# A change to a kernel

A Trainium2 kernel in Tile. Each change is traced through the code before it is run; then its result is given, and at the end why.

## The inputs

From the reference program:

~~~python
D_MODEL = 1024
BATCH = 1
SEQ = 1024
DEPTH = 1
GRID_W = 64
CTX_LEN = 256
RET_HEADS = 8
RET_DK = 64
RET_DV = 64
RET_W = RET_HEADS * RET_DK
RET_VW = RET_HEADS * RET_DV
RET_CHUNK = 128
NA_HEADS = 8
NA_DH = 64
NA_W = NA_HEADS * NA_DH
NA_WIN_H = 8
NA_WIN_W = 16
D_FF = 4 * D_MODEL
ROPE_BASE = 10000.0
EPS = 1e-6
NEG_INF = -1e30
IN_COLS = 2 * RET_W + 2 * RET_VW + 3 * NA_W + 2 * D_MODEL
SPLIT_AT = (RET_W, 2 * RET_W, 2 * RET_W + RET_VW, 2 * RET_W + 2 * RET_VW,
            2 * RET_W + 2 * RET_VW + NA_W, 2 * RET_W + 2 * RET_VW + 2 * NA_W,
            2 * RET_W + 2 * RET_VW + 3 * NA_W)
kernel_name = 'hybrid_retention_natten_dit_block'
_drawn_inputs = setup_inputs
def setup_inputs(seed: int = 0) -> dict:
    key = jax.random.key(seed)
    ks = jax.random.split(key, 18)
    def nrm(k, shape, s):
        return jax.random.normal(k, shape, jnp.float32) * s
    base_logit = jnp.asarray(np.log(2.0 ** (5 + np.arange(RET_HEADS)) - 1.0), jnp.float32)
    return {
        'x': nrm(ks[0], (BATCH, SEQ, D_MODEL), 1.0),
        'c': nrm(ks[1], (BATCH, D_MODEL), 1.0),
        'ctx': nrm(ks[2], (BATCH, CTX_LEN, D_MODEL), 1.0),
        'c_ctx': nrm(ks[3], (D_MODEL,), 1.0),
        'w_ada': nrm(ks[4], (DEPTH, D_MODEL, 6 * D_MODEL), 0.5 * D_MODEL ** -0.5),
        'b_ada': nrm(ks[5], (DEPTH, 6 * D_MODEL), 0.02),
        'norm_pre_mix': 1.0 + nrm(ks[6], (DEPTH, D_MODEL), 0.02),
        'norm_post_mix': 1.0 + nrm(ks[7], (DEPTH, D_MODEL), 0.02),
        'norm_pre_ffn': 1.0 + nrm(ks[8], (DEPTH, D_MODEL), 0.02),
        'norm_post_ffn': 1.0 + nrm(ks[9], (DEPTH, D_MODEL), 0.02),
        'w_in': nrm(ks[10], (DEPTH, D_MODEL, IN_COLS), D_MODEL ** -0.5),
        'ret_decay_logit': base_logit[None, None, :] + nrm(ks[11], (DEPTH, 2, RET_HEADS), 0.05),
        'w_ret_out': nrm(ks[12], (DEPTH, RET_VW, D_MODEL), RET_VW ** -0.5),
        'na_rpb': nrm(ks[13], (DEPTH, NA_HEADS, 2 * NA_WIN_H - 1, 2 * NA_WIN_W - 1), 0.02),
        'w_na_out': nrm(ks[14], (DEPTH, NA_W, D_MODEL), NA_W ** -0.5),
        'w_o': nrm(ks[15], (DEPTH, D_MODEL, D_MODEL), D_MODEL ** -0.5),
        'w_ff1': nrm(ks[16], (DEPTH, D_MODEL, D_FF), D_MODEL ** -0.5),
        'w_ff2': nrm(ks[17], (DEPTH, D_FF, D_MODEL), D_FF ** -0.5),
    }
def setup_inputs(seed=0):
    import zlib
    import numpy as np
    out = dict(_drawn_inputs(seed))
    spreads = {}
    factors = {'norm_pre_mix': 4.958,
     'norm_post_mix': 22.74,
     'norm_pre_ffn': 30.889,
     'norm_post_ffn': 32.518,
     'na_rpb': 30.199}
    for name, (base, spread) in spreads.items():
        noise = np.random.default_rng([zlib.crc32(name.encode()), seed]).standard_normal(out[name].shape)
        drawn = base * np.exp(spread * noise) if base else spread * noise
        out[name] = __import__('jax').numpy.asarray(drawn.astype(out[name].dtype))
    for name, factor in factors.items():
        out[name] = (out[name] * factor).astype(out[name].dtype)
    return out
~~~

## The kernel

This version passes the check below. Parts that the changes do not touch are left out, as marked.

~~~python
import itertools
from contextlib import ExitStack, nullcontext
import numpy as np
import concourse.bass as bass
import concourse.tile as tile
from concourse import mybir
from concourse.masks import make_identity
from concourse._compat import with_exitstack
F32 = mybir.dt.float32
F32R = mybir.dt.float32r
AF = mybir.ActivationFunctionType
ALU = mybir.AluOpType
I32 = mybir.dt.int32
PSUM = bass.MemoryType.PSUM
DRAM = bass.MemoryType.DRAM
D = 1024
N = 1024
NCTX = 256
H = 8
DH = 64
EPS = 1e-6
CH = 256
NC = N // CH
NEG = -1e30
NGB = 12
WO_AT = [7, 9, 11, 12]
GATE_AT = [-1 if i < 7 else round((i - 7) * 31 / (31 - 7)) for i in range(32)]
NA_AT = [-1, -1, 1, 2, 4, 5, 6, 7, 8, 10, 12, 14, 15, 15, 15, 15]
C_PD = 0
C_ND = 512
C_WI = 1024
C_WJ = 1280
C_SEL = 1284
C_BLK = 1286
C_MASK = 1288
C_COS = 2184
C_SIN = 3208
C_END = 4232
def shape_constants():
# ... lines 40 to 75 left out
    t[:, C_COS:C_COS + N] = np.tile(np.cos(ang).T, (4, 1))
    t[:, C_SIN:C_SIN + N] = np.tile(np.sin(ang).T, (4, 1))
    return t
@with_exitstack
def block_kernel(ctx: ExitStack, tc: tile.TileContext, x, c, ctx_in, c_ctx, w_ada, b_ada, n_pre_mix, n_post_mix,
# ... lines 81 to 83 left out
    class Pools:
        def __init__(self, stack, name, tags=(), side="left"):
            self.stack, self.name, self.side, self.pools = stack, name, side, {}
            for tag in tags:
                self.of(tag)
        def of(self, tag):
            if tag not in self.pools:
                self.pools[tag] = self.stack.enter_context(
                    tc.tile_pool(name=f"{self.name}_{tag}", bufs=1, side=self.side, reuse_waits="tile"))
            return self.pools[tag]
        def tile(self, shape, dt, name, tag=None, bufs=1):
            return self.of(tag or name).tile(shape, dt, name=name, tag=tag or name, bufs=bufs)
    def pool(stack, name, _, side="left", tags=()):
        return Pools(stack, name, tags, side)
    def behind(ins):
        return nullcontext() if ins is None else tc.issue_after(ins.ins)
    def bcast_rows(ap, n):
        return bass.AP(tensor=ap.tensor, offset=ap.offset, ap=[[0, 128], [1, n]])
    const = ctx.enter_context(tc.tile_pool(name="const", bufs=1))
    sbig, spre = ExitStack(), ExitStack()
    pre = pool(spre, "pre", 1, side="right", tags=("row",))
    def row():
        return pre.tile([128, N], F32, name="row", tag="row", bufs=3)
    big = pool(sbig, "big", 2, side="right", tags=("big0", "big1"))
    dram = ctx.enter_context(tc.tile_pool(name="dram", bufs=1, space=DRAM))
    ps = ctx.enter_context(tc.tile_pool(name="ps", bufs=1, space=PSUM))
    banks = {"mm": 2, "sloc": 2, "sctx": 1, "pt": 2, "po": 1}
    turn = itertools.cycle(("mm", "sloc", "mm", "sloc", "sctx"))
    def psum(tag):
        return ps.tile([128, 512], F32, name=tag, tag=tag, bufs=banks[tag])
    def acc():
        return psum(next(turn))
    ident = const.tile([128, 128], F32, name="ident")
    make_identity(nc, ident)
    small = const.tile([128, C_MASK - C_WI], F32, name="small")
# ... lines 119 to 122 left out
    def scratch(name, n, shape):
        return [dram.tile(shape, F32, name=f"{name}{k}") for k in range(n)]
# ... lines 125 to 130 left out
    ck_na = dram.tile([512, NCTX], F32, name="ck_na")
    toep = dram.tile([16 * 8, 8, 16, 24], F32, name="toep")
    toep1 = dram.tile([8, H, 31, 24], F32, name="toep1")
    grow = scratch("grow", 2, [1, D])
    arow = dram.tile([1, 4 * D], F32, name="arow")
    def split(hi_out, lo_out, src, hi_eng=None, lo_eng=None):
        first = (hi_eng or a.copy)(hi_out, src)
        (lo_eng or v).tensor_tensor(lo_out, src, hi_out.bitcast(F32), op=ALU.subtract)
        return first
    class Weights:
        def __init__(self, stack, name, raw, hi, lo, raw_pool=None, side="left"):
            self.pools = itertools.cycle([pool(stack, name, 1, side=side, tags=("raw", "hi", "lo"))] if isinstance(stack, ExitStack) else stack)
            self.bufs, self.name = (raw, hi, lo), name
            self.raw_pool = raw_pool or next(self.pools)
        def raw(self, k, n):
            return self.raw_pool.tile([128, k, n], F32, name=f"{self.name}raw", tag="raw", bufs=self.bufs[0])
        def load(self, src, k, n, lo_eng=None, halves=False, parts=1):
# ... lines 148 to 150 left out
            hi = p_.tile([128, k, n], F32R, name=f"{self.name}hi", tag="hi", bufs=self.bufs[1])
            lo = p_.tile([128, k, n], F32R, name=f"{self.name}lo", tag="lo", bufs=self.bufs[2])
            if halves:
                rv_ = raw[:].rearrange("p k (h two d) -> p two k h d", two=2, d=32)
                for s in range(2):
                    hv, lv = (t[:, :, s * 128:(s + 1) * 128].rearrange("p k (h d) -> p k h d", d=32) for t in (hi, lo))
                    split(hv, lv, rv_[:, s], lo_eng=lo_eng)
            else:
                for s in range(parts):
                    ks = slice(s * k // parts, (s + 1) * k // parts)
                    split(hi[:, ks], lo[:, ks], raw[:, ks], lo_eng=lo_eng)
            return hi, lo
    def mm3(ps, ks, l, r):
        for k in range(ks):
            lh, ll = l(0, k), l(1, k)
            rh, rl = r(0, k), r(1, k)
            pe.matmul(ps, lh, rh, start=(k == 0), stop=False)
            pe.matmul(ps, lh, rl, start=False, stop=False)
            pe.matmul(ps, ll, rh, start=False, stop=(k == ks - 1))
    chain = []
    def rsqrt(p, va, n, tag):
        it = p.tile([128, n], I32, name="it", tag=tag + "_i", bufs=2)
        v.tensor_scalar(it[:], va.bitcast(I32), 1, None, ALU.logical_shift_right)
        v.tensor_scalar(it[:], it[:], -1.0, 1597463007.0, ALU.mult, ALU.add)
        r = p.tile([128, n], F32, name="r", tag=tag + "_r", bufs=2)
        t = p.tile([128, n], F32, name="t", tag=tag + "_t", bufs=1)
        src = it[:].bitcast(F32)
        for _ in range(3):
# ... lines 179 to 184 left out
    def rstd_of(p, ss, n, tag):
        va = p.tile([128, n], F32, name="va", tag=tag + "_va", bufs=2)
        v.tensor_scalar(va[:], ss, 1.0 / D, EPS, ALU.mult, ALU.add)
        return rsqrt(p, va[:], n, tag)
    one = const.tile([128, 1], F32, name="one")
    v.memset(one[:], 1.0)
    oner = const.tile([128, 1], F32R, name="oner")
    v.tensor_copy(oner[:], one[:])
    vt = const.tile([128, 96], F32, name="vt")
    cs = const.tile([128, 8, 32], F32, name="cs")
    s1 = const.tile([128, 8, 2], F32, name="s1")
    b1 = const.tile([128, 8, 2], F32, name="b1")
    s2 = const.tile([128, 8], F32, name="s2")
    b2 = const.tile([128, 8], F32, name="b2")
    smid = ExitStack()
    mid = pool(smid, "mid", 1)
    lg = mid.tile([128, 2, H], F32, name="lg")
    lgs = mid.tile([128, H], F32, name="lgs")
    gch = mid.tile([128, H], F32, name="gch")
    kwt = mid.tile([128, H, 2, 2], F32, name="kwt")
    s0 = mid.tile([128, H, DH], F32, name="s0")
# ... lines 206 to 208 left out
    ctk = midc.tile([128, H, NCTX], F32R, name="ctk")
    ctv = midc.tile([128, 2, 512], F32, name="ctv")
    with ExitStack() as st:
        hT = [big.tile([128, 2, 8, 512], F32R, name="hT", tag=f"big{k}") for k in range(2)]
        hcp = pool(st, "hcp", 1)
        hc = hcp.tile([128, 2, 8, NCTX], F32R, name="hc")
        wp = Weights(st, "win", 3, 2, 2, side="right")
        def load_in(c0, **kw):
            return wp.load(w_in[0, :, c0:c0 + 256], 8, 256, **kw)
        sa = st.enter_context(ExitStack())
        pa = pool(sa, "pa", 1)
        def columns(pa, srcs, out):
            n = sum(src.shape[0] for src in srcs) // 128
            rows = pa.tile([n, 128], F32, name="rows", tag=f"rows{n}", bufs=1)
            r0 = 0
            for src in srcs:
                r1 = r0 + src.shape[0] // 128
                sy.dma_start(rows[r0:r1, :], src.rearrange("(k p) -> k p", p=128))
                r0 = r1
            pt0 = psum("pt")
            pe.transpose(pt0[:, :n], rows[:, :], ident[:n, :n])
            v.tensor_copy(out, pt0[:, :n])
        def loaded(src, t0, t1, tiles, after=None):
            for t in range(t0, t1):
                xt = row() if len(tiles) < 3 and src is x else pa.tile([128, D], F32, name="xt", tag="xt", bufs=7)
                with behind(after):
                    sy.dma_start(xt[:], src[0, t * 128:(t + 1) * 128, :])
                tiles.append(xt)
        def normed(tiles):
            n = len(tiles)
            ss = pa.tile([128, n], F32, name="ss", tag=f"ss{n}", bufs=2)
            for t, xt in enumerate(tiles):
                a.activation(hc[:, 1, 4:8, :].rearrange("p k n -> p (k n)"), xt[:], AF.Square, accum_out=ss[:, t:t + 1])
            r = rstd_of(pa, ss[:], n, f"x{n}")
            for t, xt in enumerate(tiles):
                v.tensor_scalar(xt[:], xt[:], r[:, t:t + 1], None, ALU.mult)
        xs, cxs, loads = [], [], []
        loaded(x, 0, 1, xs)
        columns(pa, (c[0], c_ctx, b_ada[0], n_pre_mix[0]), vt[:, 0:72])
        sy.dma_start(small[:], tab[:, C_WI:C_MASK])
        sg = pa.tile([128, 16], F32, name="sg")
# ... lines 250 to 253 left out
        def modulated(xs, f, hi, lo, m, lo_eng):
            w = len(xs) * 128
            pt = psum("pt")
            for t, xt in enumerate(xs):
                pe.transpose(pt[:, t * 128:(t + 1) * 128], xt[:, f * 128:(f + 1) * 128], ident[:])
            a.activation(hi, pt[:, :w], AF.Identity, bias=b1[:, f, m:m + 1], scale=s1[:, f, m:m + 1])
            hh = pa.tile([128, 512], F32, name="hh", tag="hh", bufs=2)
            v.tensor_scalar(hh[:, :w], pt[:, :w], s1[:, f, m:m + 1], b1[:, f, m:m + 1], ALU.mult, ALU.add)
            lo_eng.tensor_tensor(lo, hh[:, :w], hi.bitcast(F32), op=ALU.subtract)
        pcol = psum("po")[:, 0:32].rearrange("p (b m) -> p b m", m=2)
        def ada_first(p):
            ap_ = acc()
            k0, k1 = 2 * p, 2 * p + 2
            for j in range(2):
# ... lines 268 to 272 left out
                ev = prb.tile([128, 256], F32, name="ev", tag="kw", bufs=2)
# ... lines 274 to 301 left out
        def feature_major(w, lhs, half, to_ctx=False):
            p = acc()[:, :NCTX if to_ctx else 512]
            r = (lambda s, k: hc[:, s, k, :]) if to_ctx else (lambda s, k: hT[half][:, s, k, :])
            mm3(p[:], 8, lambda s, k: lhs(w[s], k), r)
            return p
        def token_major(w, t, to_ctx=False):
            p = acc()[:, :256]
            l = (lambda s, k: hc[:, s, k, t * 128:(t + 1) * 128]) if to_ctx else \
                (lambda s, k: hT[t // 4][:, s, k, (t % 4) * 128:(t % 4 + 1) * 128])
            mm3(p[:], 8, l, lambda s, k: w[s][:, k, :])
            return p
        def fm_lat(w, ch, dst, p_, scale=1.0, silu=False, blocks=False):
            for f in range(2):
                stg = row()
                for half in range(2):
                    p = feature_major(w, lambda t, k: t[:, k, f * 128:(f + 1) * 128], half)
                    so = stg[:, half * 512:(half + 1) * 512]
                    if blocks:
                        so = stg[:].rearrange("p (b r c) -> p r b c", r=16, b=8)[:, half * 8:(half + 1) * 8]
                        a.activation(so, p[:].rearrange("p (r b c) -> p r b c", r=8, b=8), AF.Copy, scale=scale)
                    elif silu:
                        sgm = prb.tile([128, 512], F32, name="sgm", tag="kw", bufs=2)
                        a.activation(sgm[:], p[:], AF.Sigmoid)
                        v.tensor_tensor(so, p[:], sgm[:], op=ALU.mult)
                    else:
                        a.activation(so, p[:], AF.Copy, scale=scale)
                sy.dma_start(dst[ch * 2 + f][:], stg[:])
        def fm_ctx(w, r0, p_):
            for f in range(2):
                p = feature_major(w, lambda t, k: t[:, k, f * 128:(f + 1) * 128], 0, True)
                stc = p_.tile([128, NCTX], F32, name="stc", tag="stc", bufs=2)
                a.copy(stc[:], p[:])
                sy.dma_start(ck_na[r0 + f * 128:r0 + (f + 1) * 128, :], stc[:])
        columns(pa, (n_pre_ffn[0], n_post_mix[0], n_post_ffn[0]), vt[:, 72:96])
        sa.close()
        pb = pool(st, "pb", 1)
        def ada_rest(n):
            ev = pb.tile([128, 512], F32, name="ev", tag="ev", bufs=1)
            for kb in range(2):
                w = wp.raw(4, 512)
                sy.dma_start(w[:], w_ada[0, kb * 512:(kb + 1) * 512, n * 512:(n + 1) * 512].rearrange("(k p) n -> p k n", p=128))
                for k in range(4):
                    s_ = cs[:, kb * 4 + k, 0:1]
                    if kb + k == 0:
                        v.tensor_scalar(ev[:], w[:, k, :], s_, None, ALU.mult)
                    else:
                        v.scalar_tensor_tensor(ev[:], w[:, k, :], s_, ev[:], ALU.mult, ALU.add)
            es = prb.tile([128, 2, 512], F32R, name="es", tag="kw", bufs=2)
            split(es[:, 0], es[:, 1], ev[:], lo_eng=g)
            pc = psum("po")[0:1, :]
            pe.matmul(pc, oner[:], es[:, 0], start=True, stop=False)
            pe.matmul(pc, oner[:], es[:, 1], start=False, stop=True)
            er = pb.tile([128, 512], F32, name="er", tag="ev", bufs=1)[0:1]
            a.copy(er, pc)
            sy.dma_start(arow[0:1, (n - 4) * 512:(n - 3) * 512], er)
            if n == 11:
                acol = pb.tile([128, 32], F32, name="acol")
# ... lines 359 to 369 left out
        z = pb.tile([128, 16], F32, name="z")
        sy.dma_start(z[:], bcast_rows(decay_logit, 16))
        zt = [pb.tile([128, 16], F32, name=f"zt{k}") for k in range(4)]
# ... lines 373 to 385 left out
        lgf = lg[:].rearrange("p d h -> p (d h)")
        v.tensor_tensor(lgf, z[:], zt[3][:], op=ALU.subtract)
        v.tensor_copy(lgs[0:64, :], lg[0:64, 0, :])
        v.tensor_copy(lgs[64:128, :], lg[64:128, 1, :])
# ... lines 390 to 395 left out
        zp = pre.tile([H, 31, 31], F32, name="zp", tag="row", bufs=3)
# ... lines 397 to 402 left out
        cos = pb.tile([128, N], F32, name="cos")
        sin = pb.tile([128, N], F32, name="sin")
# ... lines 405 to 407 left out
        def plain_fm(c0, dst, **kw):
            for ch in range(2):
                fm_lat(load_in(c0 + ch * 256), ch, dst, pb, **kw)
                ada_rest(adas.pop(0))
        def values(c0, dst, ctx_dst):
            for ch in range(2):
                w = load_in(c0 + ch * 256)
                for t in range(2):
                    p = token_major(w, t, True)
                    v.tensor_copy(ctx_dst[:, t, ch * 256:(ch + 1) * 256], p[:])
                stg = pb.tile([128, 8, 256], F32, name="stv", tag="stv", bufs=1)
                for t in range(8):
                    p = token_major(w, t)
                    a.copy(stg[:, t, :], p[:])
                sy.dma_start(dst[ch][:].rearrange("(t p) f -> p t f", p=128), stg[:])
        def roped(c0, dst, ctx_dst=None):
            for ch in range(2):
# ... lines 425 to 432 left out
                for half in range(2):
                    pa_ = feature_major(w, lambda t, k: t[:, k, 0:128], half)
                    pb_ = feature_major(w, lambda t, k: t[:, k, 128:256], half)
                    hs = slice(half * 512, (half + 1) * 512)
                    t13, t24 = (prb.tile([128, 2, 512], F32, name="tp", tag="kw", bufs=2) for _ in range(2))
# ... lines 438 to 441 left out
                    v.tensor_tensor(t4, pb_[:], cos[:, hs], op=ALU.mult)
                    g.tensor_tensor(o1[:, hs], t1, t2, op=ALU.subtract)
                    g.tensor_tensor(o2[:, hs], t3, t4, op=ALU.add)
                ada_rest(adas.pop(0))
# ... lines 446 to 450 left out
        craw = pb.tile([128, H, NCTX], F32, name="craw", tag="stv", bufs=1)
# ... lines 452 to 455 left out
        a.copy(ctf, cf)
        v.tensor_tensor(ctf[64:128], cf[64:128], ctf[64:128].bitcast(F32), op=ALU.subtract)
        plain_fm(2048, q_na, scale=0.125, blocks=True)
        crk = pb.tile([128, 2, 512], F32, name="crk")
        crv = pb.tile([128, 2, 512], F32, name="crv")
        roped(512, k_ret, crk)
        values(1024, v_ret, crv)
        for h in range(H):
            kw = pb.tile([128, 2, 2, DH], F32, name="kw", tag="kw", bufs=2)
# ... lines 465 to 475 left out
    def branch(p_, src, row, parts):
        yh = p_.tile([128, 4, N], F32R, name="yh", tag="yh", bufs=1)
        yl = p_.tile([128, 4, N], F32R, name="yl", tag="yl", bufs=1)
        for k, hs in itertools.product(range(len(src)), parts):
            yr = row(hs.stop - hs.start)
            last = sy.dma_start(yr[:], src[k][:, hs])
            split(yh[:, k, hs], yl[:, k, hs], yr[:])
        return yh, yl, last
    def ret_finish(p_, ob, va, done):
        r16 = rsqrt(p_, va[:].rearrange("p t h -> p (t h)"), 16, "h")
        ex = p_.tile([128, 8, 2, DH], F32, name="ex", tag="ex", bufs=1)
        mark = a.copy(ex[:].rearrange("p t h e -> p (t h) e"), r16[:].unsqueeze(2).broadcast_to([128, 16, DH]))
        for half in range(2):
            pt = psum("pt")
            for t in range(4):
                pe.transpose(pt[:, t * 128:(t + 1) * 128], ex[:, half * 4 + t].rearrange("p h e -> p (h e)"), ident[:])
            hs = slice(half * 512, (half + 1) * 512)
            v.tensor_tensor(ob[:, hs], ob[:, hs], pt[:], op=ALU.mult)
            done(ob, hs)
        return mark
    sy_ = ExitStack()
    with ExitStack() as sm:
        def load_twice(dst, src):
            for r in range(2):
                last = sy.dma_start(dst[r * 64:(r + 1) * 64, :], src)
            return last
        with ExitStack() as sn:
            wg = Weights(sn, "wg", 2, 2, 2, side="right")
            pn = pool(sn, "pn", 1)
            mask = pn.tile([128, 896], F32, name="mask")
# ... lines 506 to 508 left out
            for hp in range(4):
                vl = pn.tile([128, 8, 128], F32, name="vl", tag="vl", bufs=2)
# ... lines 511 to 513 left out
                for h in (2 * hp, 2 * hp + 1):
                    tt = pn.tile([128, 16, 24], F32, name="tt", tag="tt", bufs=2)
# ... lines 516 to 518 left out
                    for tag, c0, b0, nb in (("tb0", 384, 1, 2), ("tb", 0, 0, 3), ("tb7", 640, 0, 2)):
                        tb = pn.tile([128, nb * 128], F32, name="tb", tag=tag, bufs=2)
# ... lines 521 to 526 left out
                for hf in range(2):
                    for h, tbs, qs, ks in heads:
                        src = slice((h % 2) * 64, (h % 2 + 1) * 64), slice(hf * 512, (hf + 1) * 512)
                        kf = pn.tile([128, 512], F32, name="kf", tag="qf", bufs=4)
                        qf = pn.tile([128, 512], F32, name="qf", tag="qf", bufs=4)
                        load_twice(kf, k_na[hp][src])
                        load_twice(qf, q_na[hp][src])
                        qh = pn.tile([128, 512], F32R, name="qh", tag="qh", bufs=4)
                        ql = pn.tile([128, 512], F32R, name="ql", tag="ql", bufs=4)
                        kk = pn.tile([128, 512], F32R, name="kk", tag="kk", bufs=4)
                        a.copy(kk[:], kf[:])
                        v.tensor_tensor(kk[64:128], kf[64:128], kk[64:128].bitcast(F32), op=ALU.subtract)
                        split(qh[:], ql[:], qf[:])
                        qs.append((qh, ql))
                        ks.append(kk)
                yt = pn.tile([128, N], F32, name="yt", tag="yt", bufs=1)
                for cb in range(8):
                    if cb % 4 == 0:
                        po = psum("po")
                    k0 = max(cb - 1, 0)
                    nb = min(cb + 1, 7) - k0 + 1
                    nk = nb * 128
                    cuts = [(b // 4, b % 4, n) for b, n in ([(k0, 4 - k0), (4, k0 + nb - 4)] if k0 < 4 < k0 + nb else [(k0, nb)])]
                    sc = psum("sctx")
                    pr = []
                    for e, (h, tbs, qs, ks) in enumerate(heads):
                        sl = psum("sloc")
                        q_ = [q[:, (cb % 4) * 128:(cb % 4 + 1) * 128] for q in qs[cb // 4]]
                        tb = tbs[0 if cb == 0 else (2 if cb == 7 else 1)]
                        for s in range(2):
                            pe.matmul(sc[:, e * 256:(e + 1) * 256], q_[s], ctk[:, h, :], start=(s == 0), stop=(s == 1))
# ... lines 558 to 562 left out
                        mc = pn.tile([128, 4], F32, name="mc", tag="mc", bufs=6)
                        p_ = pn.tile([128, 640], F32, name="p_", tag="p", bufs=4)
# ... lines 565 to 574 left out
                    for e in range(2):
# ... lines 576 to 578 left out
                        pl = pn.tile([128, 384], F32, name="pl", tag="pl", bufs=3)
# ... lines 580 to 586 left out
                    pcs = pn.tile([128, 512], F32, name="pcs", tag="pcs", bufs=2)
                    a.copy(pcs[:], ptc[:])
                    o_ = (cb % 4) * 128
                    for t in range(nb + 2):
                        for e in range(2):
                            h = 2 * hp + e
                            if t < nb:
                                l, r = vl[:, k0 + t, e * 64:(e + 1) * 64], pls[e][:, t * 128:(t + 1) * 128]
                            else:
                                l = ctv[:, t - nb, h * 64:(h + 1) * 64]
                                r = pcs[:, (e * 2 + t - nb) * 128:(e * 2 + t - nb + 1) * 128]
                            last = pe.matmul(po[e * 64:(e + 1) * 64, o_:o_ + 128], l, r, start=(t == 0), stop=(t == nb + 1))
                    steps.append(last)
                    if cb % 4 == 3:
                        yv = yt[:].rearrange("p (r b c) -> p b r c", r=16, b=8)[:, cb - 3:cb + 1]
                        v.tensor_copy(yv, po[:].rearrange("p (b r c) -> p b r c", b=4, r=16))
                sy.dma_start(y_na[hp][:], yt[:])
            unit = 0
            for f, halves in [(f, (0, 1)) for f in range(NGB)] + [(f, (h,)) for h in range(2) for f in range(NGB, 16)]:
                w = wg.load(w_in[0, :, 3584 + f * 128:3584 + (f + 1) * 128], 8, 128, lo_eng=g)
                for half in halves:
                    hs = slice(half * 512, (half + 1) * 512)
                    stg = pn.tile([128, 512], F32, name="stg", tag="stg", bufs=3)
                    p = psum("mm")
                    at = GATE_AT[unit]
                    unit += 1
                    with behind(steps[at] if at >= 0 else None):
                        mm3(p[:], 8, lambda s, k: w[s][:, k, :], lambda s, k: hT[half][:, s, k, :])
                    a.copy(stg[:], p[:])
                    g.dma_start(gates[f * 2 + half][:], stg[:])
# ... lines 617 to 620 left out
        with ExitStack() as sr:
# ... lines 622 to 624 left out
            pnt = pr_.tile([128, 1024], F32, name="pnt")
            pdt, ndt = pnt[:, 0:512], pnt[:, 512:1024]
            def ret_load(hp):
                p_ = (pre, pra)[hp % 2]
                fs = []
                for h in (2 * hp, 2 * hp + 1):
                    kf = p_.tile([128, N], F32, name="kf", tag="row", bufs=3)
                    with behind(yn[2] if hp > 1 else None):
                        load_twice(kf, k_ret[h // 4][(h % 4) * 64:(h % 4 + 1) * 64, :])
                    fs.append(kf)
                rv = p_.tile([128, 8, 128], F32, name="rv", tag="row", bufs=3)
                sy.dma_start(rv[:], v_ret[hp // 2][:].rearrange("(t p) f -> p t f", p=128)[:, :, (hp % 2) * 128:(hp % 2 + 1) * 128])
                qkt = prq.tile([128, 6, N], F32R, name="qkt", tag=f"qkt{hp % 2}", bufs=1)
                qfs = []
                for h in (2 * hp, 2 * hp + 1):
                    qf = prq.tile([128, N], F32, name="qf", tag=f"qf{hp % 2}", bufs=2)
# ... lines 641 to 643 left out
            def ret_prepare(hp, rv, fs, qfs, qkt):
                hd = []
                for e in range(2):
# ... lines 647 to 649 left out
                    kw = prb.tile([128, NC, 2, 2, DH], F32, name="kw", tag="kw", bufs=2)
# ... lines 651 to 663 left out
                    rs = pr_.tile([128, NC, DH], F32, name="rs", tag="rs", bufs=4)
# ... lines 665 to 674 left out
                    a.copy(kk, kf[:])
                    g.tensor_tensor(kk[64:128], kf[64:128], kk[64:128].bitcast(F32), op=ALU.subtract)
                    split(qh, ql, qf[:])
                    wq = pr_.tile([128, CH], F32, name="wq", tag="wq", bufs=2)
# ... lines 679 to 681 left out
                    dt = pr_.tile([128, 512], F32, name="dt", tag="dt", bufs=4)
                    dt2 = pr_.tile([128, 512], F32, name="dt2", tag="dt2", bufs=1)
# ... lines 684 to 688 left out
            def ret_compute(hp, rv, hd):
                ob = pna.tile([128, N], F32, name="ob", tag="ob", bufs=2)
                gr = pr_.tile([128, N], F32, name="gr", tag="gr", bufs=2)
                with behind(yn[2]):
                    sy.dma_start(gr[:], g_ret[hp][:])
                va = pna.tile([128, 8, 2], F32, name="va", tag="va", bufs=2)
                for ci in range(NC):
                    if ci % 2 == 0:
                        po = psum("po")
                    cs_ = slice(ci * CH, (ci + 1) * CH)
                    sms = []
                    for qh, ql, kk, qd, dt, rs in hd:
# ... lines 701 to 705 left out
                        sd = pr_.tile([128, 512], F32, name="sd", tag="sd", bufs=4)
# ... lines 707 to 710 left out
                    for s in range(3):
                        for e in range(2):
                            qh, ql, kk, qd, dt, rs = hd[e]
                            if s == 0:
                                l, r = rs[:, ci, :], qd[:, cs_]
                            else:
                                l, r = rv[:, ci * 2 + s - 1, e * DH:(e + 1) * DH], sms[e][:, (s - 1) * CH:s * CH]
                            pe.matmul(po[e * 64:(e + 1) * 64, o_:o_ + CH], l, r, start=(s == 0), stop=(s == 2))
                    if ci % 2 == 1:
                        hs = slice((ci - 1) * CH, (ci + 1) * CH)
                        o2 = pr_.tile([128, 512], F32, name="o2", tag="o2", bufs=2)
                        a.activation(o2[:], po[:], AF.Square, scale=0.125)
                        a.activation(ob[:, hs], po[:], AF.Copy, scale=0.125)
                        g.tensor_tensor(ob[:, hs], ob[:, hs], gr[:, hs], op=ALU.mult)
                        pms = psum("pt")
# ... lines 726 to 731 left out
            yn = branch(pna, y_na, lambda n: pna.tile([128, n], F32, name="yr", tag="yr", bufs=3),
                        (slice(0, 512), slice(512, 1024)))
            with behind(yn[2]):
                sy.dma_start(pnt[:], tab[:, C_PD:C_PD + 1024])
            heads = {0: ret_prepare(0, *loads[0])}
            loads[1] = ret_load(1)
            outs = {}
            for hp in range(4):
# ... lines 740 to 744 left out
                if hp < 3:
                    ret_finish(pna, *outs[hp], lambda ob, hs: sy.dma_start(y_ret[hp][:, hs], ob[:, hs]))
        spre.close()
        wp = Weights(sy_, "wm", 2, 2, 2, side="right")
        py = pool(sy_, "py", 1, side="right", tags=("yh", "yl"))
        yr_ = branch(py, y_ret, lambda n: prb.tile([128, n], F32, name="yr", tag="kw", bufs=2), (slice(0, N),))
        last = ret_finish(pna, *outs[3], lambda ob, hs: split(yr_[0][:, 3, hs], yr_[1][:, 3, hs], ob[:, hs]))
        for f in range(8):
            w = wn.load(w_na_out[0, :, f * 128:(f + 1) * 128], 4, 128, lo_eng=g)
            for half in range(2):
                hs = slice(half * 512, (half + 1) * 512)
                p = psum("mm")
                with behind(marks[NA_AT[f * 2 + half]] if NA_AT[f * 2 + half] >= 0 else None):
                    mm3(p[:], 4, lambda s_, k: w[s_][:, k, :], lambda s_, k: yn[s_][:, k, hs])
                mo = pna.tile([128, 512], F32, name="mo", tag="mo", bufs=2)
                a.copy(mo[:], p[:])
                sy.dma_start(m_na[f * 2 + half][:], mo[:])
    smid.close()
    rawp = pool(ctx, "rawp", 1, tags=("raw",))
    big = pool(ctx, "big2", 2, tags=("big0", "big1"))
    mg = [big.tile([128, 2, 8, 512], F32R, name="mg", tag=f"big{k}") for k in range(2)]
    merged = []
    with sy_:
        pg = pool(sy_, "pg", 1)
        for f in range(8):
            w = wp.load(w_ret_out[0, :, f * 128:(f + 1) * 128], 4, 128, lo_eng=g)
            for half in range(2):
                hs = slice(half * 512, (half + 1) * 512)
                gg = pg.tile([128, 3, 512], F32, name="gg", tag="gg", bufs=4)
                for b in range(2):
                    sy.dma_start(gg[:, b], gates[(1 - b) * 16 + f * 2 + half][:])
                sy.dma_start(gg[:, 2], m_na[f * 2 + half][:])
                with behind(last):
                    a.activation(gg[:, 0:2], gg[:, 0:2], AF.Sigmoid)
                g.tensor_tensor(gg[:, 2], gg[:, 2], gg[:, 0], op=ALU.mult)
                p = acc()
                mm3(p[:], 4, lambda s_, k: w[s_][:, k, :], lambda s_, k: yr_[s_][:, k, hs])
                m = pg.tile([128, 512], F32, name="m", tag="m", bufs=2)
                v.tensor_tensor(m[:], p[:], gg[:, 1], op=ALU.mult)
                v.tensor_tensor(m[:], m[:], gg[:, 2], op=ALU.add)
                merged.append(split(mg[half][:, 0, f, :], mg[half][:, 1, f, :], m[:]))
        wraw = []
        for k in range(2):
            wr = rawp.tile([128, 2, D], F32, name="wr", tag="raw", bufs=2)
            sy.dma_start(wr[:], w_o[0, k * 256:(k + 1) * 256, :].rearrange("(k p) n -> p k n", p=128))
            wraw.append(wr)
    K2, EARLY = 4, 4
    hid_d, c12_d = scratch("hid_d", 16, [128, 2 * N]), scratch("c12_d", EARLY, [128, 512])
    wfa = pool(ctx, "wfa", 1, side="right", tags=("hi", "lo"))
    php = pool(ctx, "php", 1, tags=("hp",))
    s_tops = ExitStack()
    def less(out_, x, y):
        v.tensor_tensor(out_, x, y, op=ALU.subtract)
    def product(p, w, i, rhs):
        mm3(p[:], K2, lambda s_, k: w[s_][:, i, k * 128:(k + 1) * 128], lambda s_, k: rhs[:, s_, k, :])
        return p
    def blocks(raw):
        return raw[:].rearrange("p (h k) (f n) -> p f h k n", h=2, f=2)
    def sums(raw):
        r11, r12, r21, r22 = (blocks(raw)[:, f, h] for f in range(2) for h in range(2))
        v.tensor_tensor(r22, r21, r22, op=ALU.add)
        v.tensor_tensor(r21, r11, r21, op=ALU.subtract)
        v.tensor_tensor(r11, r22, r11, op=ALU.subtract)
        v.tensor_tensor(r12, r12, r11, op=ALU.subtract)
    def parts(p_):
        return [p_.tile([128, 4, 512], F32R, name=f"wf{o}", tag=o) for o in ("hi", "lo")]
    def part_sums(raw, p_):
        gb = parts(p_)
        split(*(t[:].rearrange("p (f hk) (n) -> p f hk n", f=2) for t in (g_[:].rearrange("p b (k n) -> p (b k) n", n=128) for g_ in gb)),
              raw[:].rearrange("p hk (f n) -> p f hk n", f=2))
        return gb
    def ff1_raw(j):
        raw = rawp.tile([128, 8, 256], F32, name="wfraw", tag="raw", bufs=2)
        sy.dma_start(raw[:], w_ff1[0, :, j * 256:(j + 1) * 256].rearrange("(k p) n -> p k n", p=128))
        return raw
    with ExitStack() as s:
        po = pool(s, "po", 1)
        spw = ExitStack()
        pw = pool(spw, "pw", 1, side="right", tags=[f"{o}{k}" for k in range(7, -1, -1) for o in ("hi", "lo")])
        wo = []
        for k in range(8):
            if k % 2 == 0 and k >= 4:
                wr = rawp.tile([128, 2, D], F32, name="wr", tag="raw", bufs=2)
                sy.dma_start(wr[:], w_o[0, k * 128:(k + 2) * 128, :].rearrange("(k p) n -> p k n", p=128))
                wraw.append(wr)
            wo.append([pw.tile([128, D], F32R, name=f"wo_{o}", tag=f"{o}{k}") for o in ("hi", "lo")])
            with behind(merged[WO_AT[k]] if k < len(WO_AT) else None):
                split(wo[k][0][:], wo[k][1][:], wraw[k // 2][:, k % 2], lo_eng=(v, g)[k % 2])
        g1 = po.tile([128, D], F32, name="g1")
        sy.dma_start(g1[:], bcast_rows(grow[0][0], D))
        b_1 = big.tile([128, 2, 2, K2, 512], F32R, name="b_1", tag="big0")
        def rows(t, xn):
            grp, t4 = divmod(t, 4)
            xt = po.tile([128, D], F32, name="xt", tag="xt", bufs=2)
            sy.dma_start(xt[:], x[0, t * 128:(t + 1) * 128, :])
            pp = []
            ss = po.tile([128, 4], F32, name="ss", tag="ss", bufs=3)
            for cc in range(2):
                p = acc()
                mm3(p[:], 8, lambda s_, k: mg[grp][:, s_, k, t4 * 128:(t4 + 1) * 128],
                    lambda s_, k: wo[k][s_][:, cc * 512:(cc + 1) * 512])
                jk = po.tile([128, 512], F32, name="jk", tag="jk", bufs=1)
                a.activation(jk[:], p[:], AF.Square, accum_out=ss[:, cc:cc + 1])
                pp.append(p)
            v.tensor_tensor(ss[:, 2:3], ss[:, 0:1], ss[:, 1:2], op=ALU.add)
            r = rstd_of(po, ss[:, 2:3], 1, "y")
            x1 = po.tile([128, D], F32, name="x1", tag="x1", bufs=2)
            for cc in range(2):
                hs = slice(cc * 512, (cc + 1) * 512)
                v.scalar_tensor_tensor(x1[:, hs], pp[cc][:], r[:], g1[:, hs], ALU.mult, ALU.mult)
            v.tensor_tensor(x1[:], x1[:], xt[:], op=ALU.add)
            sy.dma_start(x1_d[t // 2][(t % 2) * 128:(t % 2 + 1) * 128, :], x1[:])
            a.activation(xt[:], x1[:], AF.Square, accum_out=ss[:, 3:4])
            r2 = rstd_of(po, ss[:, 3:4], 1, "z")
            a.activation(xn, x1[:], AF.Copy, scale=r2[:])
        turns = [None]
        def turned(fs, xns, dst, n):
            per = 512 // n
            for i in range(0, len(fs), per):
                pt = psum(("pt", "po", "pt")[(i // per) % 3])
                for q in range(per):
                    for t, xn in enumerate(xns):
                        turns[0] = pe.transpose(pt[:, q * n + t * 128:q * n + (t + 1) * 128], xn[:, fs[i + q] * 128:(fs[i + q] + 1) * 128], ident[:])
                for q in range(per):
                    f = fs[i + q]
                    a.activation(dst(i + q), pt[:, q * n:(q + 1) * n], AF.Identity, bias=b2[:, f:f + 1], scale=s2[:, f:f + 1])
        xs = [php.tile([128, 2, D], F32, name="xn", tag="hp", bufs=2) for _ in range(2)]
        for t in range(4):
            rows(t, xs[t // 2][:, t % 2])
        xns = [xs[t // 2][:, t % 2] for t in range(4)]
        for u in range(2):
            for i in range(2):
                hh = po.tile([128, 2, 512], F32, name="hh", tag="hh", bufs=1)
                turned([u * 4 + i * 2 + k for k in range(2)], xns, lambda k: hh[:, k], 512)
                split(b_1[:, u, 0, i * 2:i * 2 + 2, :], b_1[:, u, 1, i * 2:i * 2 + 2, :], hh[:])
        def fill_load(j):
            raw = rawp.tile([128, 2, 8, 128], F32, name="wfraw", tag="raw", bufs=2)
            for i in range(2):
                sy.dma_start(raw[:, i], w_ff1[0, :, (j + i) * 256:(j + i) * 256 + 128].rearrange("(k p) n -> p k n", p=128))
            return raw
        def fill_split(raw, p_):
            ga = parts(p_)
            split(*(t[:].rearrange("p b (k n) -> p b k n", k=4) for t in ga), raw[:].rearrange("p i (h k) n -> p (i h) k n", h=2))
            return ga
        xs = [php.tile([128, 2, D], F32, name="xn", tag="hp", bufs=2) for _ in range(2)]
        cols = [slice(u * 256, (u + 1) * 256) for u in range(2)]
        b1s = [[[b_1[:, q, i, :, cols[u]].bitcast(F32) for i in range(2)] for q in range(2)] for u in range(2)]
        def turn_back(u):
            th = rawp.tile([128, 2, 4, 256], F32, name="th", tag="raw", bufs=2)
            xns = [xs[u][:, i] for i in range(2)]
            turned([4, 5, 6, 7], xns, lambda k: th[:, 0, k], 256)
            turned([0, 1, 2, 3], xns, lambda k: th[:, 1, k], 256)
            return th[:, 0], th[:, 1]
        def third_sum(u):
            q = po.tile([128, 4, 256], F32, name="q3", tag="hh", bufs=1)
            less(q[:], q22[u], q1[u])
            return q[:]
        def first_sum(u):
            less(q1[u], q1[u], b1s[u][0][0])
            less(q1[u], q1[u], b1s[u][0][1])
        def second_sum(u):
            if u == 0:
                q2.append(php.tile([128, 2, 4, 256], F32, name="q2", tag="hp", bufs=2))
            less(q2[0][:, u], q22[u], q1[u])
        def cut(t, u, q):
            split(t[:, 0, :, cols[u]], t[:, 1, :, cols[u]], q)
        q22, q1, q2 = [None] * 2, [None] * 2, []
        for t in range(4, 6):
            rows(t, xs[0][:, t % 2])
        fills = [fill_split(fill_load(0), wfa)]
        raw = fill_load(2)
        rows(6, xs[1][:, 0])
        q22[0], q1[0] = turn_back(0)
        rows(7, xs[1][:, 1])
        spw.close()
        wfc = pool(ctx, "wfc", 1, side="right", tags=("hi", "lo"))
        tops = pool(s_tops, "tops", 1, side="right", tags=("t1", "t2", "t4"))
        b_2 = big.tile([128, 2, 2, K2, 512], F32R, name="b_2", tag="big1")
        t1, t2, t4 = (tops.tile([128, 2, K2, 512], F32R, name=n) for n in ("t1", "t2", "t4"))
        t3, b22 = b_2[:, 0], b_2[:, 1]
        with behind(chain[-2]):
            q3 = third_sum(0)
        with behind(chain[-1]):
            fills.append(fill_split(raw, wfc))
            cut(b22, 0, q22[0])
            cut(t3, 0, q3)
        raws = [ff1_raw(0)]
        q22[1], q1[1] = turn_back(1)
        for j in range(EARLY):
            ga, i = fills[j // 2], j % 2 * 2
            st = [po.tile([128, D], F32, name="st", tag=tag, bufs=2)[:, 0:512] for tag in ("xt", "x1")]
            a.copy(st[0], product(acc(), ga, i, b_1[:, 0])[:])
            g.dma_start(c12_d[j][:], st[0])
            with behind(turns[0] if j == EARLY - 1 else None):
                p = product(acc(), ga, i + 1, b_1[:, 1])
            with behind(chain[-1]):
                v.tensor_tensor(st[1], st[0], p[:], op=ALU.add)
            a.activation(st[1], st[1], AF.Relu)
            a.activation(st[1], st[1], AF.Square)
            g.dma_start(hid_d[j][:, 0:512], st[1])
        with behind(chain[-1]):
            sums(raws[0])
            q3 = third_sum(1)
            cut(b22, 1, q22[1])
            cut(t3, 1, q3)
            gb0 = part_sums(raws[0], wfa)
            for u in range(2):
                first_sum(u)
                cut(t1, u, q1[u])
                second_sum(u)
            for u in range(2):
                cut(t2, u, q2[0][:, u])
    wfb = pool(ctx, "wfb", 1, tags=("hi", "lo"))
    turn8 = itertools.cycle(("mm", "sloc", "pt", "mm", "sloc", "pt", "sctx", "po"))
    for u in range(2):
        q = q2[0][:, u]
        for part in b1s[u][1]:
            less(q, q, part)
        split(t4[:, 0, :, cols[u]], t4[:, 1, :, cols[u]], q)
    raws.append(ff1_raw(1))
    raw = rawp.tile([128, 4, 4, 128], F32, name="wfraw", tag="raw", bufs=2)
# ... lines 966 to 970 left out
    for j in range(16):
        early = j < EARLY
        hp = php.tile([128, 2, 2, 512], F32, name="hp", tag="hp", bufs=2)
# ... lines 974 to 976 left out
        if early:
            gb = gb0
            if j > 0:
                raw = raws[1] if j == 1 else ff1_raw(j)
                sums(raw)
                gb = part_sums(raw, (wfa, wfc)[j % 2])
        else:
            raw = ff1_raw(j)
            ga = parts(next(wpool))
# ... lines 986 to 990 left out
        def bank():
            return psum(next(turn8))
        def add(out_, x, p, op=ALU.add):
            v.tensor_tensor(out_, x, p[:], op=op)
        if not early:
            a.copy(c12, product(bank(), ga, 0, b_1[:, 0])[:])
# ... lines 997 to 1006 left out
        add(c12, c12, p3)
        p4 = product(bank(), *((a22, j) if early else (ga, 2)), t4)
        add(c21, c21, p4, ALU.subtract)
        hf = hp[:].rearrange("p f t n -> p (f t n)")
        hf = hf[:, 512 * early:]
# ... lines 1012 to 1015 left out
    with ExitStack() as s:
        pf = pool(s, "pf", 1, side="right")
        y2t = pf.tile([128, 8, D], F32, name="y2t")
        g2 = pf.tile([128, D], F32, name="g2")
        sy.dma_start(g2[:], bcast_rows(grow[1][0], D))
        for blkn in range(8):
            hid = []
            hd = big.tile([128, 2, 2, 2, N], F32R, name="hd", tag=f"big{blkn % 2}")
            for i in range(2):
                hr = php.tile([128, 2, N], F32, name="hr", tag="hp", bufs=2)
# ... lines 1026 to 1029 left out
            for cc in range(2):
                raw = rawp.tile([128, 4, 512], F32, name="wfraw", tag="raw", bufs=2)
# ... lines 1032 to 1035 left out
            for t in range(8):
                if blkn == 7:
                    if t % 2 == 0:
                        x1s = rawp.tile([128, 2, D], F32, name="x1s", tag="raw", bufs=2)
                        sy.dma_start(x1s[:], x1_d[t // 2][:].rearrange("(k p) n -> p k n", p=128))
                    if not group:
                        ss = pf.tile([128, 2, 2], F32, name="ss", tag="ss", bufs=3)
                    group.append((t, x1s[:, t % 2]))
                for cc in range(2):
                    hs = slice(cc * 512, (cc + 1) * 512)
                    p = psum(next(turn8))
                    mm3(p[:], 4, lambda s_, k: hid[k][:, s_, t * 128:(t + 1) * 128], lambda s_, k: w2[cc][s_][:, k, :])
                    if blkn == 0:
                        a.copy(y2t[:, t, hs], p[:])
                    else:
                        v.tensor_tensor(y2t[:, t, hs], y2t[:, t, hs], p[:], op=ALU.add)
                    if blkn == 7:
                        jk = pf.tile([128, 512], F32, name="jk", tag="jk", bufs=2)
                        a.activation(jk[:], y2t[:, t, hs], AF.Square, accum_out=ss[:, cc, len(group) - 1:len(group)])
                        g.tensor_tensor(y2t[:, t, hs], y2t[:, t, hs], g2[:, hs], op=ALU.mult)
                if blkn == 7 and (len(group) == 2 or t >= 6):
                    n = len(group)
                    v.tensor_tensor(ss[:, 0, :n], ss[:, 0, :n], ss[:, 1, :n], op=ALU.add)
                    r = rstd_of(pf, ss[:, 0, :n], n, f"o{n}")
                    for i, (t_, x1) in enumerate(group):
                        for cc in range(2):
                            hs = slice(cc * 512, (cc + 1) * 512)
                            v.scalar_tensor_tensor(x1[:, hs], y2t[:, t_, hs], r[:, i:i + 1], x1[:, hs], ALU.mult, ALU.add)
                            sy.dma_start(out[0, t_ * 128:(t_ + 1) * 128, hs], x1[:, hs])
                    group = []
_INS = ['x', 'c', 'ctx', 'c_ctx', 'w_ada', 'b_ada', 'norm_pre_mix', 'norm_post_mix', 'norm_pre_ffn', 'norm_post_ffn',
        'w_in', 'ret_decay_logit', 'w_ret_out', 'na_rpb', 'w_na_out', 'w_o', 'w_ff1', 'w_ff2']
_OUTS = [((1, 1024, 1024), 'float32')]
def kernel(**inputs):
# ... lines 1070 to 1077 left out
    for name, arr in host:
        arrays[f"in_{name}_dram"] = arr
        args.append(nc.dram_tensor(f"in_{name}_dram", arr.shape, _mybir.dt.from_np(arr.dtype), kind="ExternalInput").ap())
    for i, (shape, dtype) in enumerate(_OUTS):
        dt = _mybir.dt.from_np(_np.dtype(dtype))
        args.append(nc.dram_tensor(f"out_{i}_dram", shape, dt, kind="ExternalOutput").ap())
    with _tile.TileContext(nc, schedule_with_timeline_sim=True) as tc:
        block_kernel(tc, *args)
    r = _run(nc, [arrays], core_ids=[0])
    got = tuple(r.results[0][f"out_{i}_dram"] for i in range(len(_OUTS)))
    return got[0]
~~~

## The check

Each version is built for the chip and then run in the instruction-level simulator with its race detector on. The run must end, and the outputs must be finite and agree with the reference within bounds. A version can fail by a data race, a semaphore race, a deadlock, NaN or inf, wrong values, a read of memory that it has not written, or a refusal by the build. The simulator fills memory that was never written with NaN and refuses most reads of bytes that still belong to an earlier tile. Tile gives a tile its slot at its first write; tiles of one tag take their slots in the order in which the code first writes them, while other ready work may be reordered; a deadlock over slots is found when the kernel is built.

## Change 1, to the kernel above

~~~diff
--- before.py
+++ after.py
@@ -794,7 +794,7 @@
     php = pool(ctx, "php", 1, tags=("hp",))
     s_tops = ExitStack()
     def less(out_, x, y):
-        v.tensor_tensor(out_, x, y, op=ALU.subtract)
+        return v.tensor_tensor(out_, x, y, op=ALU.subtract)
     def product(p, w, i, rhs):
         mm3(p[:], K2, lambda s_, k: w[s_][:, i, k * 128:(k + 1) * 128], lambda s_, k: rhs[:, s_, k, :])
         return p
@@ -890,15 +890,18 @@
         cols = [slice(u * 256, (u + 1) * 256) for u in range(2)]
         b1s = [[[b_1[:, q, i, :, cols[u]].bitcast(F32) for i in range(2)] for q in range(2)] for u in range(2)]
         def turn_back(u):
-            th = rawp.tile([128, 2, 4, 256], F32, name="th", tag="raw", bufs=2)
+            if u == 0:
+                th = rawp.tile([128, 2, 4, 256], F32, name="th", tag="raw", bufs=2)
+                th = th[:, 0], th[:, 1]
+            else:
+                th = [po.tile([128, 4, 256], F32, name="th", tag="x1", bufs=2)[:] for _ in range(2)]
             xns = [xs[u][:, i] for i in range(2)]
-            turned([4, 5, 6, 7], xns, lambda k: th[:, 0, k], 256)
-            turned([0, 1, 2, 3], xns, lambda k: th[:, 1, k], 256)
-            return th[:, 0], th[:, 1]
+            turned([4, 5, 6, 7], xns, lambda k: th[0][:, k], 256)
+            turned([0, 1, 2, 3], xns, lambda k: th[1][:, k], 256)
+            return th
         def third_sum(u):
             q = po.tile([128, 4, 256], F32, name="q3", tag="hh", bufs=1)
-            less(q[:], q22[u], q1[u])
-            return q[:]
+            return q[:], less(q[:], q22[u], q1[u])
         def first_sum(u):
             less(q1[u], q1[u], b1s[u][0][0])
             less(q1[u], q1[u], b1s[u][0][1])
@@ -923,7 +926,7 @@
         t1, t2, t4 = (tops.tile([128, 2, K2, 512], F32R, name=n) for n in ("t1", "t2", "t4"))
         t3, b22 = b_2[:, 0], b_2[:, 1]
         with behind(chain[-2]):
-            q3 = third_sum(0)
+            q3, _ = third_sum(0)
         with behind(chain[-1]):
             fills.append(fill_split(raw, wfc))
             cut(b22, 0, q22[0])
@@ -932,7 +935,8 @@
         q22[1], q1[1] = turn_back(1)
         for j in range(EARLY):
             ga, i = fills[j // 2], j % 2 * 2
-            st = [po.tile([128, D], F32, name="st", tag=tag, bufs=2)[:, 0:512] for tag in ("xt", "x1")]
+            st = po.tile([128, D], F32, name="st", tag="xt", bufs=2)
+            st = st[:, 0:512], st[:, 512:]
             a.copy(st[0], product(acc(), ga, i, b_1[:, 0])[:])
             g.dma_start(c12_d[j][:], st[0])
             with behind(turns[0] if j == EARLY - 1 else None):
@@ -944,9 +948,10 @@
             g.dma_start(hid_d[j][:, 0:512], st[1])
         with behind(chain[-1]):
             sums(raws[0])
-            q3 = third_sum(1)
+            q3, last = third_sum(1)
             cut(b22, 1, q22[1])
             cut(t3, 1, q3)
+        with behind(last):
             gb0 = part_sums(raws[0], wfa)
             for u in range(2):
                 first_sum(u)
~~~

### Trace

1. The hunks, in order.
 - `less` now returns the instruction made by `v.tensor_tensor`.
 - `turn_back(u)`: u = 0 keeps one [128, 2, 4, 256] tile in `rawp` tag "raw". u = 1 takes two [128, 4, 256] tiles in `po` tag "x1" (bufs=2). `turned` writes through `th[0]`, `th[1]`.
 - `third_sum` returns a pair (AP, instruction).
 - The first caller unpacks `q3, _`.
 - `st` in the EARLY loop becomes one "xt" tile cut into two 512-column halves, instead of one "xt" and one "x1" tile.
 - The second caller unpacks `q3, last`, and `part_sums(raws[0], wfa)` with everything after it moves from `behind(chain[-1])` to `behind(last)`.

2. `less` and its return value. `behind` reads `ins.ins`, so `last` must carry that field. `split` returns the result of `a.copy`, stored in `merged` and used in `behind(merged[WO_AT[k]])`, so builders of this family return such an object. `last` is a vector `tensor_tensor` built by the same kind of call. The other users of `less` (`first_sum`, `second_sum`, the t4 loop) discard the value. Both callers of `third_sum` unpack the pair, and `cut` gets `q3` as an AP both times. Types agree.

3. Shapes in `turn_back`. For u = 0, `th = th[:, 0], th[:, 1]` gives two views [128, 4, 256]. For u = 1, each `po.tile(...)[:]` is [128, 4, 256]. The lambdas run after `th` is rebound, so `th[0][:, k]` is [128, 256]. With n = 256, `per` is 2: i = 0 uses `pt` and writes k = 0, 1; i = 2 uses `po` and writes k = 2, 3. All four k of `th[0]` come from f 4..7, then all four of `th[1]` from f 0..3. That is 1024 of 1024 columns each, so no byte is left unwritten. The return unpacks into `q22[1], q1[1]` in the same order as before. The name `po` in this closure is the pool made by `po = pool(s, "po", 1)`, as `third_sum` already needs.

4. Tag "x1" slots. First writes in code order: rows 0 to 7 (eight tiles, alternating over two slots), then `th[0]`, `th[1]`. Nothing follows, since `st` left this tag. Does `th[0]` wait on something that waits on it? It needs row 6's x1 freed: its readers are the DMA to `x1_d`, the Square activation and the Copy into `xn`. `th[1]` needs row 7's x1, with the same readers. Row 7's Copy comes before the transposes of `xs[1]` anyway. Both tile() calls come first, but the slot is given at the first write, and those occur in order 0, 1. No cycle. Size: 4·256·4 = 4096 bytes, equal to D·4 = 4096, so the slot does not grow.

5. Tag "raw" slots (bufs=2). The sequence is now fill 0, fill 2, th (u = 0), `raws[0]`, `raws[1]`, then the [128, 4, 4, 128] tile. The u = 0 tile waits for fill 0, freed by `fill_split(fill_load(0), wfa)`. `raws[0]` waits for fill 2, freed by `fill_split(raw, wfc)`, which is behind `chain[-1]` and needs the space of `pw` after row 7. `raws[1]` waits for u = 0's tile or `raws[0]`; the first ends with `second_sum(0)` and `cut(t1, 0, ...)`, the second with `part_sums`. Neither of those needs `raws[1]`. The old order had one more tenant, so pressure falls.

6. Life of the moved tiles. `q1[1]` and `q22[1]` now live in `po`, which closes with `s`, and `wfb` is opened after it. Is there a later reader? The printed later code reads only `q2[0][:, u]` and `b1s`. Lines 966 to 970 are left out, and the printed lines do not show their contents. In the passing version, however, the tile written after `raws[1]` likely needs the second raw slot while `raws[1]` is still held for j = 1, and if so the old `th` had to be dead by then. The last printed read is `second_sum(1)`, inside `s`.

7. Tag "xt" slots. Rows 0 to 7 are followed by four `st` tiles. For j = 0: `a.copy(st[0], ...)` writes columns 0 to 511, the DMA to `c12_d[0]` reads them, `v.tensor_tensor(st[1], st[0], p[:])` writes 512 to 1023, Relu and Square act in place there, and the DMA writes `hid_d[0][:, 0:512]`. The ranges are disjoint: the DMA reading the low half does not meet the writes to the high half, and the vector add only reads the low half. j = 2 takes the slot of j = 0 after both its DMAs; j = 3 that of j = 1. Could j = 2 stall in a ring? Those DMAs wait on the add, which is behind `chain[-1]`, and on `p`; only at j = 3 is `p` behind `turns[0]`, the last transpose of `turn_back(1)`. That transpose uses `pt`/`po` banks freed by activations into the "x1" tiles, not into `st`. The ring does not form. The add has PSUM as its only PSUM input (`p`), with `st[0]` in SBUF, which is legal.

8. `behind(last)`. The block adds an edge only on the vector engine: the low halves of `part_sums`, `first_sum`, the low halves of the cuts, and `second_sum` go behind `last`. What does `last` need? `q22[1]`, `q1[1]` complete, and the single "hh" slot freed from `q3` of u = 0, whose readers are the two halves of `cut(t3, 0, q3)`. That cut needs b_2 in "big1", free after row 7's reads of `mg[1]`. None of these lies in the new block. `sums(raws[0])` stays before, and `part_sums` still depends on it by data. No instruction required by `last` is behind it.

9. Do the moved instructions lose an order they needed? The edge is NoSync, for ordering only; Tile's own tracking covers the data. `last` reads `q1[1]` before `first_sum(1)` overwrites it in place, a tracked write-after-read on one tile. Next, `gb0` in `wfa` needs `fills[0]` released, that is the products of j = 0 and 1, which do not wait on `last`. `q2` takes an "hp" slot after `xs[0]`'s transposes are done. The scalar halves of the splits carry no edge and wait only on data and slots.

10. `turns[0]` when j = 3: `turn_back(1)` is called before the loop and still sets it, so the meaning is unchanged. PSUM tags and counts are untouched.

11. Weighing. The riskiest new access is the activation of `turn_back(1)` into the "x1" slots that rows 6 and 7 used. It is closed by the Copy into `xn` preceding the transposes, and by `st` no longer asking for "x1". The second risk, a cycle through `behind(last)`, closes because the inputs of `last` come only from `turn_back(1)` and `cut(t3, 0, q3)`. The values are computed by the same operations in the same data order. The forecast is that the version passes; the remaining doubt is in the left-out lines 966 to 970 and the builder's schedule.

Verdict before the run: it passes the check (chance of passing: 90 in 100).

### Result

The version passed the check. It also gave the right result on a Trainium2 chip.

## Why change 1 passed

A near version deadlocked:

~~~text
DeadlockException: Deadlock detected!
Tile po_9868 (needed by I-9869, InstMatmult from kernel.py::867) is waiting for a slot of tag 'po' (without tag= or offset=, a tile's tag is its name) of pool 'ps' (bufs=1); all of that tag's slots are held by po_9854.
Tile th_9846 (needed by I-9852, InstActivation from kernel.py::870) is waiting for a slot of tag 'raw' of pool 'rawp_raw' (bufs=2); all of that tag's slots are held by th_9673, wfraw_9844.
If the tiles on a line above must be live at the same time, raise bufs= for their tag or give some of them another tag.
  line 1084, in kernel: with _tile.TileContext(nc, schedule_with_timeline_sim=True) as tc:
~~~

From that version to this one:

~~~diff
--- before.py
+++ after.py
@@ -891,9 +891,13 @@
         b1s = [[[b_1[:, q, i, :, cols[u]].bitcast(F32) for i in range(2)] for q in range(2)] for u in range(2)]
         def turn_back(u):
-            th = rawp.tile([128, 2, 4, 256], F32, name="th", tag="raw", bufs=2)
+            if u == 0:
+                th = rawp.tile([128, 2, 4, 256], F32, name="th", tag="raw", bufs=2)
+                th = th[:, 0], th[:, 1]
+            else:
+                th = [po.tile([128, 4, 256], F32, name="th", tag="x1", bufs=2)[:] for _ in range(2)]
             xns = [xs[u][:, i] for i in range(2)]
-            turned([4, 5, 6, 7], xns, lambda k: th[:, 0, k], 256)
-            turned([0, 1, 2, 3], xns, lambda k: th[:, 1, k], 256)
-            return th[:, 0], th[:, 1]
+            turned([4, 5, 6, 7], xns, lambda k: th[0][:, k], 256)
+            turned([0, 1, 2, 3], xns, lambda k: th[1][:, k], 256)
+            return th
         def third_sum(u):
             q = po.tile([128, 4, 256], F32, name="q3", tag="hh", bufs=1)
@@ -932,5 +936,6 @@
         for j in range(EARLY):
             ga, i = fills[j // 2], j % 2 * 2
-            st = [po.tile([128, D], F32, name="st", tag=tag, bufs=2)[:, 0:512] for tag in ("xt", "x1")]
+            st = po.tile([128, D], F32, name="st", tag="xt", bufs=2)
+            st = st[:, 0:512], st[:, 512:]
             a.copy(st[0], product(acc(), ga, i, b_1[:, 0])[:])
             g.dma_start(c12_d[j][:], st[0])
~~~

The place most likely to break is `with behind(last):`. It queues `part_sums`, `first_sum` and `second_sum` behind `third_sum(1)`, which reads the tiles of `turn_back(1)`.

The near version also has `behind(last)` but keeps the u = 1 `th` in tag 'raw'. Its message shows `th_9846` waiting there while `th_9673` and `wfraw_9844` hold both slots. These are likely the u = 0 `th` and `raws[0]`. Releasing `th_9673` needs `second_sum(0)`, and releasing `wfraw_9844` needs `part_sums(raws[0], wfa)`. Vector instructions of both stand behind `last`, and `last` needs `th_9846`: a cycle. The `po_9868` line likely follows from it, since the blocked activations cannot empty the PSUM banks.

Here `th = [po.tile([128, 4, 256], F32, name="th", tag="x1", bufs=2)[:] for _ in range(2)]` takes slots whose previous tenants, the x1 tiles of rows 6 and 7, end without `last`. `st` now sits in "xt", so nothing follows on "x1".

The kernel before the change had only `behind(chain[-1])` there, and nothing queued behind `third_sum(1)`: the sums of u = 0 could be issued before `third_sum(1)` and free a raw slot.

The deciding rule, from the code and the message: a slot's release must not be ordered behind an instruction that needs that slot.

The trace in hindsight. The forecast was right. Steps 4 and 8 decided it: the "x1" slots are freed by rows 6 and 7, and nothing that `last` needs is behind `last`. Step 5 counted one tenant fewer in "raw" but did not say that this tenant would close a cycle with `behind(last)`.

Step 7 is false in "Those DMAs wait on the add". Only the DMA to `hid_d` does; the one to `c12_d[j]` reads `st[0]` and waits on `a.copy`. The conclusion stands.

Step 6 leaned on left-out lines in saying that the old `th` "had to be dead by then". The pass settles that doubt for this version, and the one about the builder's schedule.

To carry over. when an issue-order edge is added behind an instruction, list which slots the queued instructions release, and check that no input of that instruction is waiting for one of those releases.
